# A change to a kernel

A Trainium2 kernel in Tile. Each change is traced through the code before it is run; then its result is given, and at the end why.

## The inputs

From the reference program:

~~~python
D_MODEL = 1024
BATCH = 1
SEQ = 256
DEPTH = 1
PLE_DIM = 256
HEAD_DIM = 64
D_MIX = D_MODEL
SB_HEADS = D_MIX // 2 // HEAD_DIM
RET_HEADS = D_MIX // 2 // HEAD_DIM
SB_WIDTH = SB_HEADS * HEAD_DIM
RET_WIDTH = RET_HEADS * HEAD_DIM
D_IN = 3 * SB_WIDTH + 4 * RET_WIDTH
Q_BLOCK = 128
RET_CHUNK = 128
ROPE_BASE = 10000.0
N_EXPERTS = 32
TOP_K = 4
D_EXPERT = D_MODEL
SWIGLU_LIMIT = 7.0
SWIGLU_ALPHA = 1.702
MOE_BLOCK = 128
EPS = 1e-6
DEPTH_2 = 2
CHUNK = 64
N_MIXERS = 2
N_LAYERS_A = (DEPTH_2 + 1) // 2
N_LAYERS_B = DEPTH_2 // 2
SGU_BLOCK = 128
SGU_WIDTH = 2 * D_MODEL
SGU_GROUPS = 16
SGU_GROUP_DIM = SGU_WIDTH // SGU_GROUPS
RWKV_HEAD_DIM = 64
RWKV_HEADS = D_MODEL // RWKV_HEAD_DIM
DECAY_LORA = 64
AAA_LORA = 64
MV_LORA = 32
GATE_LORA = 128
FFN_HIDDEN = 4 * D_MODEL
RMS_EPS = 1e-6
LN_EPS = 1e-5
GN_EPS = 64e-5
_drawn_inputs = setup_inputs
def setup_inputs(seed=0):
    out = dict(first_inputs(seed))
    for name, value in second_inputs(seed + 1).items():
        if name != "x":
            out[name + "_2"] = value
    return out
def setup_inputs(seed=0):
    import zlib
    import numpy as np
    out = dict(_drawn_inputs(seed))
    spreads = {}
    factors = {'sb_q_gain': 3.634,
     'sb_k_gain': 2.885,
     'b_up_gate': 5.627,
     'b_down': 6.476,
     'g_ple_norm': 8.0,
     'sgu_b_in_2': 6.988,
     'sgu_ln_g_2': 5.258,
     'sgu_ln_b_2': 8.0,
     'rwkv_w_lora_a_2': 8.0,
     'rwkv_w_lora_b_2': 8.0,
     'rwkv_a0_2': 7.311,
     'rwkv_k_k_2': 29.043,
     'rwkv_k_a_2': 5.419,
     'rwkv_ln_g_2': 6.317,
     'rwkv_ln_b_2': 28.106}
    for name, (base, spread) in spreads.items():
        noise = np.random.default_rng([zlib.crc32(name.encode()), seed]).standard_normal(out[name].shape)
        drawn = base * np.exp(spread * noise) if base else spread * noise
        out[name] = __import__('jax').numpy.asarray(drawn.astype(out[name].dtype))
    for name, factor in factors.items():
        out[name] = (out[name] * factor).astype(out[name].dtype)
    return out
~~~

## The kernel

This version passes the check below. Parts that the changes do not touch are left out, as marked.

~~~python
from contextlib import ExitStack
from itertools import chain
import numpy as np
import concourse.bass as bass
import concourse.tile as tile
from concourse import mybir
F32 = mybir.dt.float32
F32R = mybir.dt.float32r
BF16 = mybir.dt.bfloat16
I32 = mybir.dt.int32
U32 = mybir.dt.uint32
AF = mybir.ActivationFunctionType
ALU = mybir.AluOpType
AX = mybir.AxisListType
S = 256
D = 1024
KD = D // 128
NT = S // 128
EXP = 32
# ... lines 20 to 93 left out
    out, at = {}, 0
# ... lines 95 to 98 left out
def small_arrays(i):
    cols = np.concatenate([np.asarray(f(i)).reshape(n, 128) for _, n, f in col_layout()]).T
    rows = np.concatenate([np.asarray(f(i)).reshape(1, n) for _, n, f in row_layout()], axis=1)
    out = {"cols": cols, "rows": rows}
    for n, tables in enumerate(const_tables()):
        out[f"consts{n}"] = np.concatenate(list(tables.values()), axis=1)
    return {k: np.ascontiguousarray(v) for k, v in out.items()}
class Net:
    def __init__(self, tc, ctx, a):
        self.tc, self.nc, self.ctx, self.a = tc, tc.nc, ctx, a
        self.const = ctx.enter_context(tc.tile_pool(name="const", bufs=1))
        self.wp = ctx.enter_context(tc.tile_pool(name="wp", bufs=RING))
        self.res = ctx.enter_context(tc.tile_pool(name="res", bufs=1))
# ... lines 112 to 118 stand in the diff
    def pump(self):
        while self.queue:
            if self.queue[0][0] == "end":
                self.live.append((*self.queue.pop(0), None))
                continue
            room = next((r for r in self.rooms if r[1]), None)
# ... lines 125 to 128 left out
            if kind == "slot":
                self.slots.append(t)
# ... lines 131 to 133 left out
            self.live.append((kind, v, room))
# ... lines 135 to 137 left out
    def extend(self, pool, n):
        self.rooms.append([pool, n, n])
# ... lines 140 to 142 left out
    def get(self):
        _, v, room = self.live.pop(0)
        self.got.append(room)
        return v
# ... lines 147 to 157 left out
    def split(self, src, pool, tag, bufs, engine=None):
        shape = [128] + list(src.shape[1:])
        hi = pool.tile(shape, F32R, tag=tag + "h", name=tag + "h", bufs=bufs)
        lo = pool.tile(shape, F32R, tag=tag + "l", name=tag + "l", bufs=bufs)
        return self.split_to(src, hi, lo, engine)
    def split_to(self, src, hi, lo, engine=None):
        nc = self.nc
        nc.scalar.activation(out=hi, in_=src, func=AF.Copy)
        (engine or nc.vector).tensor_tensor(lo, src, hi.bitcast(F32), op=ALU.subtract)
# ... lines 167 to 170 left out
    def fill_one(self, engine=None):
        kind, w, _ = self.live[0]
# ... lines 173 to 178 left out
        self.half = 1 - self.half
# ... lines 180 to 182 left out
    def gran(self, ahead=True):
# ... lines 184 to 188 left out
    def granules(self, ctx, side="right"):
        if self.gp:
            return
        self.gp = ctx.enter_context(self.tc.tile_pool(name="gran", bufs=1, side=side))
# ... lines 193 to 202 left out
    def bank(self, tag, bufs, shape=(128, 512)):
# ... lines 204 to 206 left out
    def tp(self):
        return self.bank("tp", 2)
    def ms(self):
        return self.bank("ms", 2)
# ... lines 211 to 220 left out
    def col(self, name):
        o, n = self.coff[name]
        return self.ct[:, o : o + n]
# ... lines 224 to 227 left out
        at, width = offsets([(name, v.shape[1]) for name, v in const_tables()[n].items()])
# ... lines 229 to 234 left out
    def rstd(self, out, ssq, n, eps):
        nc = self.nc
        nc.vector.tensor_scalar(out, ssq, 1.0 / n, eps, op0=ALU.mult, op1=ALU.add)
        nc.scalar.activation(out=out, in_=out, func=AF.Sqrt)
        nc.vector.reciprocal(out=out, in_=out)
    def square(self, x, t, c):
        junk = self.small.tile([128, 512], BF16, tag="junk", name="junk", bufs=1)
        self.nc.scalar.activation(
            out=junk, in_=x[:, t, c * 512 : (c + 1) * 512], func=AF.Square, accum_out=self.ssq[:, t, c : c + 1]
        )
    def squares(self, x):
        self.ssq = self.small.tile([128, NT, 2], F32, tag="ssq", name="ssq")
        for t in range(NT):
            for c in range(2):
                self.square(x, t, c)
    def factors(self):
        ss = self.small.tile([128, NT], F32, tag="ss", name="ss")
        rs = self.small.tile([128, NT], F32, tag="rs", name="rs")
        self.nc.vector.tensor_tensor(ss, self.ssq[:, :, 0], self.ssq[:, :, 1], op=ALU.add)
        self.rstd(rs, ss, D, 1e-6)
        return rs
    def load_sqrt(self):
        d = self.small.tile([128, 1], F32, tag="sqrt", name="sqrt")
        self.nc.scalar.activation(out=d, in_=self.tab("ones")[:, 0:1], func=AF.Sqrt)
    def spread(self, rs, pool):
        nc = self.nc
        p = self.ms()
        for t in range(NT):
            d = self.small.tile([128, 128], F32, tag="diag", name="diag")
            nc.vector.tensor_scalar(d, self.tab("ident"), rs[:, t : t + 1], None, op0=ALU.mult)
            nc.tensor.matmul(p[:, t * 128 : (t + 1) * 128], self.tab("ones"), d, start=True, stop=True)
# ... lines 266 to 284 stand in the diff
        lo = pool.tile([128, KD, S], F32R, tag="xTl", name="xTl")
# ... lines 286 to 294 stand in the diff
                pp[t, c], [v[:, t * 128 : (t + 1) * 128] for v in xk], [v[:, 0, c * 512 : (c + 1) * 512] for v in w], k == 0, k == nk - 1
            )
        k0 = 0
        if begun:
            k0 = begun[0]
            begun[1](product)
        nxt = get(k0)
        for k in range(k0, nk - 2):
            w, xk, nxt = self.gran(), nxt, get(k + 1)
            for c in range(2):
                for t in range(NT):
# ... lines 306 to 315 stand in the diff
            for kk in range(2):
# ... lines 317 to 322 stand in the diff
        for k0 in range(0, KD, 4):
            for m0 in range(0, 4, 2):
                w = self.gran()
                order = [(m, kk) for m in range(2) for kk in range(4)] if k0 else [(m, kk) for kk in range(4) for m in range(2)]
                for m, kk in order:
                    k = k0 + kk
                    self.mm3(pp[m0 + m][:, :S], [v[:, kk, m * 128 : (m + 1) * 128] for v in w], [v[:, k] for v in x], k == 0, k == KD - 1)
                if k0:
                    for m in range(2):
                        finish(m0 + m, pp[m0 + m][:, :S])
                n = k0 // 2 + m0 // 2
                if n in after:
                    after[n]()
    def splitter(self, src, pool, bufs=3):
        return lambda k: self.split(src[:, k], pool, "xs", bufs)
    def add_to(self, x, scale=None):
        self.ssq = self.small.tile([128, NT, 2], F32, tag="ssq", name="ssq")
        self.load_sqrt()
        def finish(t, c, p):
            o = x[:, t, c * 512 : (c + 1) * 512]
            if scale is None:
                self.nc.vector.tensor_tensor(o, o, p, op=ALU.add)
            else:
                self.nc.vector.scalar_tensor_tensor(o, p, scale[:, t : t + 1], o, op0=ALU.mult, op1=ALU.add)
            self.square(x, t, c)
        return finish
    def mixers(self, x, xs, room):
        with ExitStack() as ctx, ExitStack() as early:
            self.granules(ctx, "left")
            mr = ctx.enter_context(self.tc.tile_pool(name="mxr", bufs=1))
            mp = early.enter_context(self.tc.tile_pool(name="mx", bufs=1, side="right"))
            def done():
                early.close()
                self.extend(room.enter_context(self.tc.tile_pool(name="more", bufs=1, side="right")), MORE)
            self._mixers(x, xs, mp, mr, done)
    def rope_tables(self, mp):
# ... lines 359 to 386 left out
        for nm, gname in (("rq", "rq_gain"), ("rk", "rk_gain")):
            tab = mp.tile([128, 2, NT, 64], F32, name="rope" + nm)
            for half in range(2):
                for i in range(2):
                    src = half if i == 0 else 1 - half
                    g = self.row(gname)[:, src * 32 : src * 32 + 32].unsqueeze(1).to_broadcast([128, NT, 32])
                    nc.vector.scalar_tensor_tensor(
                        tab[:, i, :, half * 32 : half * 32 + 32], sc[:, 1 - i], -1.0 if i and not half else 1.0, g, op0=ALU.mult, op1=ALU.mult
# ... lines 395 to 397 left out
    def _mixers(self, x, xs, mp, mr, done):
        nc = self.nc
        H, HD = 8, 64
        ident = self.tab("ident")
        flat = lambda v: v.rearrange("p h d -> p (h d)")
        z = mp.tile([128, H, 384], F32, name="z", tag="z")
        sp = mp.tile([128, H, 384], F32, name="sp", tag="sp")
        self.load_tables(1, mp)
        qT = xs.rearrange("p t (a s) -> p (t a) s", s=S).rearrange("p (m h) s -> p m h s", h=2)
# ... lines 407 to 413 stand in the diff
        rs_x = self.factors()
        rgT = mr.tile([128, 4, S], F32, name="rgT")
        raws, psum, T, V, rope = {}, {}, {}, {}, {}
        def chunk(nm):
            pp = psum[nm] = [self.acc() for t in range(NT)]
            for k0 in range(0, KD, 2):
                w = self.gran()
                for kk in range(2):
                    k = k0 + kk
                    for t in range(NT):
                        self.mm3(pp[t], [v[:, k, t * 128 : (t + 1) * 128] for v in xT], [v[:, kk] for v in w], k == 0, k == KD - 1)
                yield
        def heads(nm):
            pp = psum[nm]
            raw = mp.tile([128, NT, H, HD], F32, name="raw", tag="raw", bufs=3)
            ss = self.small.tile([128, NT * H], F32, tag="ssh", name="ssh")
            for t in range(NT):
                sq = mp.tile([128, H, HD], F32, name="sq", tag="sq", bufs=3)
                nc.scalar.activation(out=flat(sq), in_=pp[t], func=AF.Square, scale=rs_x[:, t : t + 1])
                nc.vector.tensor_reduce(out=ss[:, t * H : (t + 1) * H], in_=sq, axis=AX.X, op=ALU.add)
                nc.scalar.activation(out=flat(raw[:, t]), in_=pp[t], func=AF.Copy, scale=rs_x[:, t : t + 1])
                yield
            rs = self.small.tile([128, NT * H], F32, tag="rsh", name="rsh")
            self.rstd(rs, ss, HD, 1e-6)
            if nm[0] == "r":
                nc.vector.tensor_tensor(rs, rs, self.tab(nm + "_dec"), op=ALU.mult)
            r = raw.rearrange("p t h d -> p (t h) d")
            nc.gpsimd.tensor_tensor(r, r, rs.unsqueeze(2).to_broadcast([128, NT * H, HD]), op=ALU.mult)
# ... lines 442 to 457 left out
        def heads_T(nm):
            raw = raws[nm]
            out = T[nm] = qT if nm[1] == "q" else mp.tile([128, 4, S], F32, name="kT", tag="kT")
            for pr in range(0, 4, 2):
                pt = self.tp()
# ... lines 463 to 540 left out
        def gate(rsb):
            pp = [self.acc() for m in range(4)]
# ... lines 543 to 555 left out
        def normed(t):
# ... lines 557 to 559 left out
            rs = self.small.tile([128, H], F32, tag="grs", name="grs")
# ... lines 561 to 570 left out
        def yb_T():
            for pr in range(0, 4, 2):
                pt = self.tp()
# ... lines 574 to 586 left out
        self.together((4, chunk("rq")), (6, chain(heads_T("aq"), heads("ak"))))
        self.together((4, chunk("rk")), (12, chain(heads_T("ak"), sb_scores())), (5, heads("rq")))
# ... lines 589 to 593 left out
        self.together((4, gate(rsb)), (8, chain(sb_weights(0), sb_weights(4))))
        nc.scalar.activation(out=rgT, in_=rgT, func=AF.Silu)
        yb = mr.tile([128, NT, H, HD], F32, name="yb")
        scs = mp.tile([128, H, 384], F32, name="scs", tag="sp")
        catT = mr.tile([128, KD, S], F32, name="catT", tag="xTh")
        self.together((8, ret_scores()))
        self.load_sqrt()
        self.together((4, chain(ret_values(0), ret_values(1))))
        self.together((4, chain(sb_values(0), sb_values(2))), (6, chain(normed(0), normed(1))))
        done()
        halves = mr.tile([128, 4, 2, S], F32R, name="halves", tag="xTl")
        def get(k):
            if k == 4:
                yb_T()
            return self.split_to(catT[:, k], halves[:, k % 4, 0], halves[:, k % 4, 1])
        self.ssq = self.small.tile([128, NT, 2], F32, tag="ssq", name="ssq")
        def finish(t, c, p):
            o = x[:, t, c * 512 : (c + 1) * 512]
# ... lines 612 to 618 stand in the diff
        hT = tp_.tile([128, KD, S], F32, name="mhT")
        def evac(k, p):
            g = self.col("g_ffn")[:, k : k + 1]
            if k % 2:
# ... lines 623 to 629 stand in the diff
        gates = mp.tile([128, NT, EXP], F32, name="gates")
        mask = tp_.tile([128, NT, EXP], F32, name="mask")
        mask16 = tp_.tile([128, NT, EXP], BF16, name="mask16")
        rank = mp.tile([128, NT, EXP], F32, name="rank")
# ... lines 634 to 637 left out
        hot = tp_.tile([128, NT, 4, EXP], F32, name="hot")
        wr = self.wr.rearrange("p k e -> p (k e)")
        for t in range(NT):
            p = self.ms()
            for k in range(KD):
                nc.tensor.matmul(
                    p[:, :128], hT[:, k, t * 128 : (t + 1) * 128], wr[:, k * EXP : k * EXP + 128], start=k == 0, stop=k == KD - 1
                )
            nc.vector.scalar_tensor_tensor(lg[:, t], p[:, :EXP], rs[:, t : t + 1], self.row("b_router"), op0=ALU.mult, op1=ALU.add)
# ... lines 647 to 649 left out
        iota = self.tab("iota")[:, :EXP].unsqueeze(1).to_broadcast([128, 4, EXP])
        for t in range(NT):
            nc.vector.tensor_tensor(hot[:, t], iota, idf[:, t, 0:4].unsqueeze(2).to_broadcast([128, 4, EXP]), op=ALU.is_equal)
# ... lines 653 to 655 left out
        p = self.ms()
# ... lines 657 to 724 left out
    def onehot(self, slots, rs, engine=None):
        o = self.ma.tile([128, NT, 2, CAP], F32, name="oh", tag="oh")
        for i, (rank, e) in enumerate(slots):
            for t in range(NT):
                (engine or self.nc.gpsimd).tensor_scalar(
                    o[:, t, i], self.tab("iota"), rank[:, t, e : e + 1], rs[:, t : t + 1], op0=ALU.is_equal, op1=ALU.mult
                )
        return o.rearrange("p t i s -> p t (i s)")
    def gated_onehot(self, slots, gates, engine=None):
        g = self.ma.tile([128, NT, 2, CAP], F32, name="go", tag="go")
        for i, (rank, e) in enumerate(slots):
            for t in range(NT):
                (engine or self.nc.gpsimd).tensor_scalar(
                    g[:, t, i], self.tab("iota"), rank[:, t, e : e + 1], gates[:, t, e : e + 1], op0=ALU.is_equal, op1=ALU.mult
                )
        return g.rearrange("p t i s -> p t (i s)")
    def gather(self, o, xs, xeT):
        nc = self.nc
        for c in range(2):
            p = self.tp()
            for j in range(4):
                f0 = (4 * c + j) * 128
                for t in range(NT):
                    nc.tensor.matmul(p[:, j * 128 : (j + 1) * 128], xs[:, t, f0 : f0 + 128], o[:, t], start=t == 0, stop=t == NT - 1)
            g = self.col("g_ffn")[:, 4 * c : 4 * c + 4].unsqueeze(2).to_broadcast([128, 4, 128])
            nc.vector.tensor_tensor(xeT[:, 4 * c : 4 * c + 4], p.rearrange("p (j s) -> p j s", j=4), g, op=ALU.mult)
            yield
    def gate_T(self, go, goT):
        nc = self.nc
        p = self.tp()
        for t in range(NT):
            nc.tensor.transpose(p[:, t * 128 : (t + 1) * 128], go[:, t], self.tab("ident"))
        nc.scalar.activation(out=goT, in_=p[:, :S], func=AF.Copy)
        yield
    def slot_tiles(self):
        return self.ma.tile([128, KD, 128], F32, name="xeT", tag="xeT", bufs=2), self.ma.tile([128, S], F32, name="goT", tag="goT", bufs=2)
    def up(self, sel, xeT, pieces, between=()):
        nc = self.nc
        between = iter(between)
        banks = [self.acc() for _ in range(4)]
# ... lines 765 to 774 left out
        for _ in between:
# ... lines 776 to 783 left out
        for c in range(2):
# ... lines 785 to 787 left out
            nc.vector.tensor_scalar(g, banks[c], 7.0, None, op0=ALU.min)
            nc.scalar.activation(out=o, in_=g, func=AF.Sigmoid, scale=1.702)
            nc.vector.tensor_scalar(l, banks[2 + c], 7.0, -7.0, op0=ALU.min, op1=ALU.max)
# ... lines 791 to 793 left out
    def down(self, h, pieces):
        nc = self.nc
        hT = self.mp.tile([128, KD, 128], F32, name="hT", tag="hT")
        for c in range(2):
            p = self.tp()
            for j in range(4):
                nc.tensor.transpose(p[:, j * 128 : (j + 1) * 128], h[:, c * 512 + j * 128 :][:, :128], self.tab("ident"))
            nc.vector.tensor_copy(hT[:, 4 * c : 4 * c + 4].rearrange("p j s -> p (j s)"), p)
        banks = [self.acc() for _ in range(2)]
        for k in range(0, KD, 2):
            w = next(pieces)
            for kk in range(2):
                for c, p in enumerate(banks):
                    for i in range(2):
                        nc.tensor.matmul(
                            p[i * 64 : i * 64 + 64], hT[:, k + kk, i * CAP : (i + 1) * CAP], w[i][:, kk, c * 512 : (c + 1) * 512],
                            start=k + kk == 0, stop=k + kk == KD - 1,
                        )
        next(pieces)
        y = self.mp.tile([128, D], F32, name="y", tag="y")
        for c, p in enumerate(banks):
            nc.scalar.activation(out=y[:, c * 512 : (c + 1) * 512], in_=p, func=AF.Copy)
# ... lines 816 to 828 stand in the diff
            self.extend(room.enter_context(tc.tile_pool(name="rest", bufs=1, side="right")), REST)
            m1 = ctx.enter_context(tc.tile_pool(name="moe1", bufs=1))
            self.ma = ctx.enter_context(tc.tile_pool(name="moea", bufs=1))
            pair = lambda e: [(rank, e), (rank, e + 1)]
            with tc.tile_pool(name="moe0", bufs=1) as m0:
                steps = self.route(x, m1, m0)
                rank, gates, rs = next(steps)
                xeT, goT = self.slot_tiles()
                for _ in self.gather(self.onehot(pair(0), rs, nc.vector), xs, xeT):
                    pass
                next(steps)
            with tc.tile_pool(name="moeb", bufs=1) as mb:
                self.expert_biases(mb)
                go = self.gated_onehot(pair(0), gates)
                self.up_biases(m1, mb)
                first = self.down_biases(x, gates, mb)
                next(first)
            self.mp = ctx.enter_context(tc.tile_pool(name="moe", bufs=1))
# ... lines 847 to 856 stand in the diff
                    oh, go = self.onehot(pair(e + 2), rs), self.gated_onehot(pair(e + 2), gates)
                    between += [self.gather(oh, xs, nxt[0]), self.gate_T(go, nxt[1])]
                pieces = self.pair_pieces()
                sel = [self.sel16[:, e + i : e + i + 1] for i in range(2)]
                h = self.up(sel, xeT, pieces, chain(*between))
                wait = (self.down(h, pieces), goT)
                if nxt:
                    xeT, goT = nxt
                if e == 8:
                    self.withdraw()
                if e == 10:
                    room.close()
# ... lines 869 to 878 stand in the diff
            self.free()
            self.free()
            if n in (7, 11):
                yield None
    def overflow(self, x, xs, rank, gates, rs):
        nc, tc, a = self.nc, self.tc, self.a
        most = nc.values_load(self.most, min_val=0, max_val=S)
        with tc.If(most > CAP):
            with tc.tile_pool(name="ovf", bufs=1) as op, tc.For_i(0, EXP, 1) as e:
                re = op.tile([128, NT, 1], F32, name="re")
                ge = op.tile([128, NT, 1], F32, name="ge")
                se = op.tile([96, 1], BF16, name="se")
                nc.gpsimd.dma_start(out=re, in_=rank[:, :, bass.ds(e, 1)], allow_slow_non_contiguous=True)
                nc.gpsimd.dma_start(out=ge, in_=gates[:, :, bass.ds(e, 1)], allow_slow_non_contiguous=True)
                nc.gpsimd.dma_start(out=se, in_=self.sel16[:, bass.ds(e, 1)], allow_slow_non_contiguous=True)
                def pieces():
                    for n in range(12):
                        w = op.tile([128, PIECE], F32, tag="ow", name="ow")
                        src, nk = (a["w_up_gate"], 1) if n < 8 else (a["w_down"], 2)
                        r0 = n % 8 * nk * 128
                        w = w.rearrange("p (k n) -> p k n", k=nk)
                        nc.gpsimd.dma_start(
                            out=w, in_=src[0][bass.ds(e, 1), r0 : r0 + nk * 128].rearrange("a (k p) n -> p (a k) n", p=128)
                        )
                        yield w, w
                        if n in (7, 11):
                            yield None
                for base in range(CAP, S, 2 * CAP):
                    ps = pieces()
                    slots = []
                    for b in (base, base + CAP):
                        r = op.tile([128, NT, 1], F32, name="rb", tag="rb", bufs=2)
                        nc.gpsimd.tensor_scalar(r, re, -float(b), None, op0=ALU.add)
                        slots.append((r, 0))
                    xeT, goT = self.slot_tiles()
                    for _ in chain(self.gather(self.onehot(slots, rs), xs, xeT), self.gate_T(self.gated_onehot(slots, ge), goT)):
                        pass
                    for _ in self.combine(x, self.down(self.up([se, se], xeT, ps), ps), goT):
                        pass
    def ple_ahead(self, pool):
        nc, tc, a = self.nc, self.tc, self.a
        self.pe = pool.tile([128, NT, D], F32, name="pe")
        with tc.tile_pool(name="plea", bufs=1) as pp:
            p = pp.tile([128, NT, 256], F32, name="p")
            nc.gpsimd.dma_start(out=p, in_=a["p"][0, 0].rearrange("(t p) d -> p t d", p=128))
            pt = self.tp()
            for k in range(2):
                for t in range(NT):
                    nc.tensor.transpose(pt[:, (k * NT + t) * 128 :][:, :128], p[:, t, k * 128 : (k + 1) * 128], self.tab("ident"))
            pT = pp.tile([128, 2, S], F32, name="pT")
            nc.vector.tensor_copy(pT.rearrange("p k s -> p (k s)"), pt)
            w = self.get()
            for t in range(NT):
                for c in range(2):
                    b = self.ms()
# ... lines 934 to 937 left out
                    nc.vector.tensor_copy(self.pe[:, t, c * 512 : (c + 1) * 512], b)
            self.free()
    def ple(self, x):
        nc, tc, a = self.nc, self.tc, self.a
# ... lines 942 to 954 stand in the diff
                nc.scalar.activation(out=o, in_=b, func=AF.Sigmoid, scale=rs[:, t : t + 1])
                e = nc.gpsimd if t else nc.vector
# ... lines 957 to 969 stand in the diff
            nc.vector.tensor_tensor(rs2, rs, rs, op=ALU.mult)
            h = fp.tile([128, 32, S], F32, name="h1")
            for n in range(8):
                def finish(m, p):
# ... lines 974 to 981 stand in the diff
        self.se = res.tile([128, 16, 128], F32, name="sgu_e")
        with tc.tile_pool(name="sguw", bufs=1) as sp:
            ws = sp.tile([128, 16, 128], F32, name="ws")
            nc.gpsimd.dma_start(out=ws, in_=a["sgu_w_s_2"][0].rearrange("g i j -> i g j"))
            nc.vector.memset(ws[0:64, :, 64:128], 0.0)
            nc.gpsimd.dma_start(out=self.se, in_=a["sgu_b_s_2"][0:1].partition_broadcast(128).rearrange("p a g i -> p (a g) i"))
            for g in range(0, 16, 4):
                p = self.tp()
# ... lines 990 to 992 left out
            for g in range(0, 16, 4):
                p = self.ms()
                nc.tensor.matmul(p, self.tab("ones"), self.wsT[:, g : g + 4].rearrange("p g i -> p (g i)"), start=True, stop=True)
                for j in range(4):
                    nc.vector.scalar_tensor_tensor(
                        self.se[:, g + j], p[:, j * 128 : (j + 1) * 128], self.col("sgu_b")[:, g + j : g + j + 1], self.se[:, g + j],
# ... lines 999 to 1004 left out
            in_=self.a["sgu_b_in_2"][:, 2048:].partition_broadcast(128).rearrange("p a n -> p (a n)"),
        )
    def sgu(self, x):
        nc, tc, a = self.nc, self.tc, self.a
# ... lines 1009 to 1022 stand in the diff
                    nc.vector.bn_stats(out=st[:, t, c], in_=o)
            mv = sp.tile([128, NT, 2], F32, name="mv")
            rv = sp.tile([128, NT], F32, name="rv")
            for t in range(NT):
# ... lines 1027 to 1032 left out
            rsb = self.spread(rs, sp)
            for n in range(4):
                def finish(m, p):
                    m += 4 * n
                    z = sp.tile([128, S], F32, tag="gate", name="gate", bufs=3)
                    nc.vector.tensor_tensor(z, p, rsb, op=ALU.mult)
                    nc.scalar.activation(out=u[:, m], in_=z, func=AF.Gelu, bias=self.col("sgu_bu")[:, m : m + 1])
                self.chunk_W(xT, finish)
            def gated(g):
                p = self.ms() if g % 2 else self.tp()
                for t in range(NT):
                    nc.tensor.matmul(p[:, t * 128 : (t + 1) * 128], v[:, t, g * 128 : (g + 1) * 128], self.wsT[:, g], start=True, stop=True)
                s = sp.tile([128, NT, 128], F32, tag="gate", name="gate", bufs=3)
                nc.vector.scalar_tensor_tensor(
                    s, p[:, :S].rearrange("p (t i) -> p t i", t=NT), self.col("sgu_g")[:, g : g + 1],
                    self.se[:, g].unsqueeze(1).to_broadcast([128, NT, 128]), op0=ALU.mult, op1=ALU.add,
                )
                nc.vector.tensor_tensor(u[:, g], u[:, g], s.rearrange("p t i -> p (t i)"), op=ALU.mult)
                return self.split(u[:, g], sp, "xs", 3)
            ahead = [gated(0), gated(1)]
            def get(k):
# ... lines 1054 to 1060 stand in the diff
            self._rwkv(x, rp, gc, ctx)
        self.give(7)
    def _rwkv(self, x, rp, gc, ctx):
        nc, tc, a = self.nc, self.tc, self.a
        NCH, C, HP = 4, 64, 8
        ident = self.tab("ident")
        small, col = self.small, self.col
        mm = nc.tensor.matmul
        left, right, late = ExitStack(), ExitStack(), ExitStack()
# ... lines 1070 to 1081 left out
        tiles = [self.scratch() for _ in range(7)]
# ... lines 1083 to 1087 left out
        rm2 = right.enter_context(tc.tile_pool(name="rm2", bufs=1, side="right"))
        rm = left.enter_context(tc.tile_pool(name="rm", bufs=1))
# ... lines 1090 to 1094 left out
        lo = rm.tile([128, 2 * S], F32, name="lo")
# ... lines 1096 to 1104 left out
        mu = col("mu")
        rs = self.factors()
        diag = []
        for t in range(NT):
            diag.append(small.tile([128, 128], F32, tag="diag", name="diag"))
            nc.vector.tensor_scalar(diag[t], ident, rs[:, t : t + 1], None, op0=ALU.mult)
# ... lines 1111 to 1113 left out
        def halves(ks, to, engine):
            hi, rest = to[0][:, ks], to[1][:, ks]
            nc.scalar.activation(out=hi, in_=xm[:, ks], func=AF.Copy)
            engine.tensor_tensor(rest, xm[:, ks], hi.bitcast(F32), op=ALU.subtract)
        def ready(k):
            mixed(1, k)
            halves(slice(k, k + 1), xA, nc.vector)
        def evac(k, p):
            nc.scalar.activation(out=hT[:, k, 1:], in_=p, func=AF.Copy, scale=col("nmix")[:, 8 + k : 9 + k])
# ... lines 1123 to 1129 stand in the diff
        nc.vector.tensor_tensor(
            bonus, self.tab("bsel").unsqueeze(1).to_broadcast([128, HP, 2]), col("r_k").unsqueeze(2).to_broadcast([128, HP, 2]), op=ALU.mult
        )
        nc.gpsimd.memset(lo, 0.0)
# ... lines 1134 to 1138 left out
        def gate_mix(k):
            nc.scalar.activation(out=xg[:, k], in_=xx[:, k], func=AF.Copy, scale=mu[:, 40 + k : 41 + k])
            nc.gpsimd.tensor_tensor(xg[:, k], xg[:, k], hT[:, k, 1:], op=ALU.add)
        def lora_a():
            p = self.ms()
# ... lines 1144 to 1149 left out
            nc.scalar.activation(out=lo[64:128, S:], in_=p[64:128, :S], func=AF.Copy)
            nc.scalar.activation(out=lo[0:64, :S], in_=p[0:64, :S], func=AF.Tanh)
        def lora_b(m):
            p = self.acc()
            mm(p, lb[:, m * 128 : (m + 1) * 128], lo, start=True, stop=True)
            nc.scalar.activation(out=cum[:, m], in_=p[:, :S], func=AF.Sigmoid, bias=col("w0")[:, m : m + 1])
            nc.scalar.activation(out=kka[:, m], in_=p[:, S:], func=AF.Sigmoid, bias=col("a0")[:, m : m + 1])
# ... lines 1157 to 1169 left out
        squares = {}
        def key(m, p):
            if m % 2 == 0:
                squares[m] = rm2.tile([128, 2, S], F32, name="sqk", tag="sqk", bufs=4)
# ... lines 1174 to 1195 left out
        def half(n, f):
# ... lines 1197 to 1339 left out
        def factors(i):
            f = tiles[1][:, 1024 + i % 2 * 512 :][:, :512].rearrange("p (m s) -> p m s", m=2)
            nc.gpsimd.tensor_tensor(f, r[:, 2 * i : 2 * i + 2], k2[:, 2 * i : 2 * i + 2], op=ALU.mult)
            for j in range(2):
                g, m = (2 * i + j) // 4, (2 * i + j) % 4
                for c in range(NCH):
                    o = c * 8 + m * 2
                    mm(pb[g * 64 : g * 64 + 64, o : o + 2], f[:, j, c * C : (c + 1) * C], bonus[:, 2 * i + j], start=True, stop=True)
# ... lines 1348 to 1411 left out
        def maps(c):
            br, be = blk[c % 2], blk[2 + c % 2]
            last = c == NCH - 1
# ... lines 1415 to 1429 left out
            def total(g, j0):
# ... lines 1431 to 1433 left out
                for j in range(2):
                    m = 4 * g + j0 + j
                    kt = kz[:, 1 + m * NCH + c]
                    lo, hi = (kt, sel) if g == 0 else (sel, kt)
# ... lines 1438 to 1479 left out
        def normed(c, h0=0, n=8):
# ... lines 1481 to 1484 left out
            rs = small.tile([128, 8], F32, tag="grs", name="grs")
# ... lines 1486 to 1498 left out
        def turned(c):
            p = self.tp()
            for j in range(4):
                nc.tensor.transpose(p[:, j * 128 : (j + 1) * 128], Y[:, c, j * 128 : (j + 1) * 128], ident)
            p4 = p.rearrange("p (j g t) -> p g j t", j=4, g=2)
            for g in range(2):
                nc.scalar.activation(out=yT[:, 4 * g : 4 * g + 4, c * C : (c + 1) * C], in_=p4[:, g], func=AF.Copy)
            yield
        first, out = maps(0), values_out()
        for _ in range(2):
            next(first)
        for _ in range(4):
# ... lines 1511 to 1522 left out
        before = normed(c - 1)
# ... lines 1524 to 1526 left out
        xp = ctx.enter_context(tc.tile_pool(name="ro", bufs=1))
        xs = [[xp.tile([128, S], F32R, name=f"xs{k}{i}") for i in range(2)] for k in range(KD)]
        def operand(k, t, engine=None):
            ts = slice(t * 128, t * 128 + 128)
            return self.split_to(yT[:, k, ts], *[v[:, ts] for v in xs[k]], engine)
        ahead = 3
        for _ in range(2):
            self.fill_one(nc.gpsimd)
        self.together((2, before))
        for k in range(ahead):
            operand(k, 0, nc.gpsimd)
        w = [self.grans.pop(0) for _ in range(2)]
        last = [normed(c, h0, 4) for h0 in (0, 4)]
        self.together((4, last[0]))
        self.fill_one(nc.gpsimd)
        w.append(self.grans.pop(0))
        self.together((4, last[1]))
        def begun(product):
            for t in range(NT):
                if t:
                    self.together((1, turned(c - 1)), (1, turned(c)))
                    for k in range(ahead):
                        operand(k, t)
                for k in range(ahead):
                    for n in range(2):
                        product(t, n, k, w[k], xs[k])
        def get(k):
# ... lines 1554 to 1560 stand in the diff
            first = first[0] if first else 0
            steps += [(first + (1 - first) * i / n, j) for i in range(n)]
        for _, j in sorted(steps):
            next(streams[j][1])
# ... lines 1565 to 1567 left out
    def final(self, x, out):
        nc = self.nc
        rs = self.factors()
        for c in range(2):
            cs = slice(c * 512, (c + 1) * 512)
            nc.vector.scalar_tensor_tensor(x[:, 0, cs], x[:, 0, cs], rs[:, 0:1], self.fg[:, cs], op0=ALU.mult, op1=ALU.mult)
            nc.scalar.activation(out=x[:, 1, cs], in_=x[:, 1, cs], func=AF.Copy, scale=rs[:, 1:2])
# ... lines 1575 to 1577 left out
def pieces_T(w, nk=2):
    return [("T", w[r : r + nk * 128].rearrange("(k p) n -> p k n", p=128)) for r in range(0, w.shape[0], nk * 128)]
# ... lines 1580 to 1603 left out
def all_pieces(a):
# ... lines 1605 to 1609 left out
    ffn = [pieces_C(a["ffn_w1_2"][i], "W") + pieces_T(a["ffn_w2_2"][i]) for i in range(2)]
# ... lines 1611 to 1617 left out
def network(tc, a, out):
    with ExitStack() as ctx, tc.manual_schedule():
# ... lines 1620 to 1625 left out
        with ExitStack() as gc:
            with ExitStack() as c:
                mx = c.enter_context(tc.tile_pool(name="moex", bufs=1))
                xs = mx.tile([128, NT, D], F32, name="xs")
# ... lines 1630 to 1641 left out
            with tc.tile_pool(name="fin", bufs=1) as fp:
# ... lines 1643 to 1660 left out
~~~

## The check

Each version is built for the chip and then run in the instruction-level simulator with its race detector on. The run must end, and the outputs must be finite and agree with the reference within bounds. A version can fail by a data race, a semaphore race, a deadlock, NaN or inf, wrong values, a read of memory that it has not written, or a refusal by the build. The simulator fills memory that was never written with NaN and refuses most reads of bytes that still belong to an earlier tile. Tile gives a tile its slot at its first write; tiles of one tag take their slots in the order in which the code first writes them, while other ready work may be reordered; a deadlock over slots is found when the kernel is built. The race detector takes semaphore waits and drains, with what follows from them, as order. Queue order serves between TensorE's matmuls and transposes, except in the row-tile case below; on another engine it does not order a compute instruction's write after an earlier compute instruction's read, whatever the distance. It also counts as data races, when nothing orders them, two engines on one PSUM bank and 32-partition quadrant, reads included; two matmuls from different row tiles of one tiling mode into one bank and quadrant; and two Pool instructions in which different Q7 cores both read or both write the same 16 partitions, the cores being counted from each operand's start partition. A wait on an engine's compute instruction covers its earlier compute instructions. Most reads of SBUF or PSUM bytes last written under another tensor's name are refused, padding included.

## Change 1, to the kernel above

~~~diff
--- before.py
+++ after.py
@@ -112,7 +112,7 @@
         self.small = ctx.enter_context(tc.tile_pool(name="small", bufs=2))
         self.ps = ctx.enter_context(tc.tile_pool(name="ps", bufs=1, space=bass.MemoryType.PSUM))
         self.queue, self.live, self.slots, self.rooms = [], [], [], [[self.wp, RING, RING]]
-        self.gp, self.grans, self.half, self.got = None, [], 0, []
+        self.gp, self.grans, self.half, self.got, self.ahead = None, [], 0, [], None
     def stream(self, pieces):
         self.queue += pieces
         self.pump()
@@ -266,19 +266,27 @@
         out = pool.tile([128, S], F32, tag="rsb", name="rsb")
         nc.scalar.activation(out=out, in_=p[:, :S], func=AF.Copy)
         return out
-    def to_T(self, x, evac, scale=None):
-        banks = [self.tp(), self.tp(), self.ms(), self.ms()]
+    def turn(self, x, n, scale=None):
+        banks = [self.ms(), self.ms()] if n else [self.tp(), self.tp()]
         for i, pt in enumerate(banks):
-            for n in range(2):
+            for j in range(2):
                 for t in range(NT):
-                    o, v = pt[:, (n * NT + t) * 128 :][:, :128], x[:, t, (4 * n + i) * 128 :][:, :128]
+                    o, v = pt[:, (j * NT + t) * 128 :][:, :128], x[:, t, (4 * n + 2 * j + i) * 128 :][:, :128]
                     if scale:
                         self.nc.tensor.matmul(o, v, scale[t], start=True, stop=True)
                     else:
                         self.nc.tensor.transpose(o, v, self.tab("ident"))
-        for n in range(2):
+        return banks
+    def turned(self, banks, n, evac):
+        for j in range(2):
             for i, pt in enumerate(banks):
-                evac(4 * n + i, pt[:, n * S : (n + 1) * S])
+                evac(4 * n + 2 * j + i, pt[:, j * S : (j + 1) * S])
+    def turn_ahead(self, x):
+        self.ahead = self.turn(x, 0)
+    def halves_T(self, x, evac):
+        banks, self.ahead = self.ahead or self.turn(x, 0), None
+        self.turned(banks, 0, evac)
+        return lambda: self.turned(self.turn(x, 1), 1, evac)
     def to_T3(self, x, gain, pool):
         nc = self.nc
         hi = pool.tile([128, KD, S], F32R, tag="xTh", name="xTh")
@@ -286,9 +294,8 @@
         def evac(k, p):
             nc.scalar.activation(out=hi[:, k], in_=p, func=AF.Copy, scale=gain[:, k : k + 1])
             nc.vector.scalar_tensor_tensor(lo[:, k], p, gain[:, k : k + 1], hi[:, k].bitcast(F32), op0=ALU.mult, op1=ALU.subtract)
-        self.to_T(x, evac)
-        return hi, lo
-    def proj_T(self, get, nk, finish, begun=None):
+        return (hi, lo), self.halves_T(x, evac)
+    def proj_T(self, get, nk, finish, begun=None, then=None):
         pp = {(t, c): self.acc() for c in range(2) for t in range(NT)}
         def product(t, c, k, w, xk):
             self.mm3(
@@ -306,10 +313,12 @@
                     product(t, c, k, w, xk)
         last = [(nk - 2, self.gran(), nxt), (nk - 1, self.gran(False), get(nk - 1))]
         for t, c, n in ((0, 0, 0), (1, 0, 0), (0, 1, 0), (0, 0, 1), (1, 0, 1), (1, 1, 0), (0, 1, 1), (1, 1, 1)):
+            if then and n and t and c:
+                then()
             product(t, c, *last[n])
             if n:
                 finish(t, c, pp[t, c])
-    def chunk_T(self, x):
+    def chunk_T(self, x, after={}):
         pp = [self.acc() for t in range(NT)]
         for k0 in range(0, KD, 2):
             w = self.gran()
@@ -317,6 +326,8 @@
                 k = k0 + kk
                 for t in range(NT):
                     self.mm3(pp[t], [v[:, k, t * 128 : (t + 1) * 128] for v in x], [v[:, kk] for v in w], k == 0, k == KD - 1)
+                if k in after:
+                    after[k]()
         return pp
     def chunk_W(self, x, finish, after={}):
         pp = [self.acc() for m in range(4)]
@@ -407,7 +418,8 @@
         nc.gpsimd.memset(qT, 0.0)
         sbq = mp.tile([128, 1], F32, name="sbq")
         nc.vector.tensor_scalar(sbq, self.col("sbq"), 0.125, None, op0=ALU.mult)
-        xT = self.to_T3(x, self.col("g_mix"), mr)
+        xT, late = self.to_T3(x, self.col("g_mix"), mr)
+        late()
         self.fill()
         self.load_sqrt()
         self.squares(x)
@@ -612,7 +624,7 @@
             nc.vector.tensor_tensor(o, o, p, op=ALU.add)
             self.square(x, t, c)
             nc.gpsimd.tensor_copy(xs[:, t, c * 512 : (c + 1) * 512], o)
-        self.proj_T(get, KD, finish)
+        self.proj_T(get, KD, finish, then=lambda: self.turn_ahead(x))
     def route(self, x, mp, tp_):
         nc = self.nc
         ident = self.tab("ident")
@@ -623,7 +635,7 @@
                 nc.scalar.activation(out=hT[:, k], in_=p, func=AF.Copy, scale=g)
             else:
                 nc.vector.tensor_scalar(hT[:, k], p, g, None, op0=ALU.mult)
-        self.to_T(x, evac)
+        self.halves_T(x, evac)()
         rs = mp.tile([128, NT], F32, name="mrs")
         nc.vector.tensor_copy(rs, self.factors())
         lg = tp_.tile([128, NT, EXP], F32, name="lg")
@@ -816,13 +828,13 @@
         return y
     def combine(self, x, y, goT):
         nc = self.nc
-        for t in range(NT):
-            for c in range(2):
+        for c in range(2):
+            for t in range(NT):
                 p = self.ms()
                 nc.tensor.matmul(p, goT[:, t * 128 : (t + 1) * 128], y[:, c * 512 : (c + 1) * 512], start=True, stop=True)
                 o = x[:, t, c * 512 : (c + 1) * 512]
                 nc.vector.tensor_tensor(o, o, p, op=ALU.add)
-            yield
+                yield
     def moe(self, x, xs, room, opened, aside={}):
         nc, tc, a = self.nc, self.tc, self.a
         with ExitStack() as ctx:
@@ -847,10 +859,12 @@
             wait = None
             for e in range(0, EXP, 2):
                 between = [] if e else [self.gate_T(go, goT)]
-                if wait:
-                    between.append(self.combine(x, *wait))
+                if e + 2 == EXP:
+                    for _ in self.combine(x, *wait):
+                        pass
+                    self.overflow(x, xs, rank, gates, rs)
                 else:
-                    between.append(first)
+                    between.append(self.combine(x, *wait) if e else first)
                 nxt = None
                 if e + 2 < EXP:
                     nxt = self.slot_tiles()
@@ -869,10 +883,12 @@
                     opened()
                 if e in aside:
                     aside[e]()
-            for _ in self.combine(x, *wait):
-                pass
+            last = self.combine(x, *wait)
+            for _ in range(3):
+                next(last)
+            self.turn_ahead(x)
+            next(last)
             self.fill()
-            self.overflow(x, xs, rank, gates, rs)
     def pair_pieces(self):
         for n in range(12):
             yield self.get(), self.get()
@@ -942,13 +958,10 @@
         with ExitStack() as ctx:
             pp = ctx.enter_context(tc.tile_pool(name="ple", bufs=1))
             self.granules(ctx)
-            xT = self.to_T3(x, self.col("g_ple"), pp)
+            xT, late = self.to_T3(x, self.col("g_ple"), pp)
             self.fill()
-            self.load_sqrt()
-            self.squares(x)
-            rs = self.factors()
-            self.ssq = self.small.tile([128, NT, 2], F32, tag="ssq", name="ssq")
             gate = pp.tile([128, NT, D], F32, name="gate")
+            rs = None
             def finish(t, c, b):
                 cs = slice(c * 512, (c + 1) * 512)
                 o = gate[:, t, cs]
@@ -957,13 +970,23 @@
                 e.tensor_tensor(o, o, self.pe[:, t, cs], op=ALU.mult)
                 nc.vector.tensor_tensor(x[:, t, cs], x[:, t, cs], o, op=ALU.add)
                 self.square(x, t, c)
-            self.proj_T(lambda k: [v[:, k] for v in xT], KD, finish)
-    def ffn(self, x, gain):
+            def get(k):
+                nonlocal rs
+                if k == 1:
+                    late()
+                if k == 2:
+                    self.load_sqrt()
+                    self.squares(x)
+                    rs = self.factors()
+                    self.ssq = self.small.tile([128, NT, 2], F32, tag="ssq", name="ssq")
+                return [v[:, k] for v in xT]
+            self.proj_T(get, KD, finish, then=lambda: self.turn_ahead(x))
+    def ffn(self, x, gain, then=None):
         nc, tc = self.nc, self.tc
         with ExitStack() as ctx:
             fp = ctx.enter_context(tc.tile_pool(name="ffn", bufs=1))
             self.granules(ctx)
-            xT = self.to_T3(x, gain, fp)
+            xT, late = self.to_T3(x, gain, fp)
             self.fill()
             rs = self.factors()
             rs2 = fp.tile([128, NT], F32, name="rs2")
@@ -974,8 +997,8 @@
                     r = fp.tile([128, S], F32, tag="relu", name="relu", bufs=3)
                     nc.scalar.activation(out=r, in_=p, func=AF.Relu)
                     nc.vector.tensor_tensor(h[:, 4 * n + m], r, r, op=ALU.mult)
-                self.chunk_W(xT, finish)
-            self.proj_T(self.splitter(h, fp), 32, self.add_to(x, rs2))
+                self.chunk_W(xT, finish, {} if n else {0: late})
+            self.proj_T(self.splitter(h, fp), 32, self.add_to(x, rs2), then=then)
     def sgu_consts(self, res):
         nc, tc, a = self.nc, self.tc, self.a
         self.wsT = res.tile([128, 16, 128], F32, name="wsT")
@@ -1009,14 +1032,14 @@
         with ExitStack() as ctx:
             sp = ctx.enter_context(tc.tile_pool(name="sgu", bufs=1))
             self.granules(ctx)
-            xT = self.to_T3(x, self.col("nmix")[:, 0:8], sp)
+            xT, late = self.to_T3(x, self.col("nmix")[:, 0:8], sp)
             self.fill()
             rs = self.factors()
             u = sp.tile([128, 16, S], F32, name="u")
             v = sp.tile([128, NT, 2048], F32, name="v")
             st = sp.tile([128, NT, 4, 6], F32, name="st")
             for c in range(4):
-                for t, p in enumerate(self.chunk_T(xT)):
+                for t, p in enumerate(self.chunk_T(xT, {} if c else {1: late})):
                     o = v[:, t, c * 512 : (c + 1) * 512]
                     nc.vector.scalar_tensor_tensor(o, p, rs[:, t : t + 1], self.vb[:, c], op0=ALU.mult, op1=ALU.add)
                     nc.scalar.activation(out=o, in_=o, func=AF.Gelu)
@@ -1054,7 +1077,7 @@
                 if k + 2 < 16:
                     ahead.append(gated(k + 2))
                 return ahead.pop(0)
-            self.proj_T(get, 16, self.add_to(x))
+            self.proj_T(get, 16, self.add_to(x), then=lambda: self.turn_ahead(x))
     def rwkv(self, x, gc):
         with ExitStack() as ctx:
             rp = ctx.enter_context(self.tc.tile_pool(name="rk", bufs=1))
@@ -1123,7 +1146,9 @@
             nc.gpsimd.tensor_tensor(xx[:, k], hT[:, k, :S], hT[:, k, 1:], op=ALU.subtract)
             if k > 1:
                 ready(k - 2)
-        self.to_T(x, evac, diag)
+        banks = [self.turn(x, n, diag) for n in range(2)]
+        for n in range(2):
+            self.turned(banks[n], n, evac)
         for k in (6, 7):
             ready(k)
         nc.vector.tensor_scalar(ka1, col("k_a"), -1.0, 1.0, op0=ALU.mult, op1=ALU.add)
@@ -1554,7 +1579,7 @@
             for t in range(NT):
                 operand(k, t)
             return xs[k]
-        self.proj_T(get, KD, self.add_to(x), (ahead, begun))
+        self.proj_T(get, KD, self.add_to(x), (ahead, begun), lambda: self.turn_ahead(x))
     def together(self, *streams):
         steps = []
         for j, (n, _, *first) in enumerate(streams):
~~~

### Trace

1. The hunks, in order.
- `__init__`: adds `self.ahead = None`.
- `to_T` becomes `turn`/`turned`/`turn_ahead`/`halves_T`: half 0 into two "tp" banks, half 1 into two "ms" banks, new column indices.
- `to_T3` returns `(hi, lo)` and a closure for half 1; `proj_T` gains `then`.
- `proj_T` tail: `then()` before product (1,1,1).
- `chunk_T`: `after[k]` hook.
- `_mixers`: `late()` at once; `then=turn_ahead(x)`.
- `route`: `halves_T(x, evac)()`.
- `combine`: loops swapped, four yields instead of two.
- `moe`: at e=30, `combine` drained and `overflow` moved before `up`; the tail calls `turn_ahead` between steps 3 and 4.
- `ple`: `late`, `squares`, `factors` move into `get`; `then`.
- `ffn`, `sgu`: `late` hooks, `then`.
- `_rwkv`: both `turn` calls, then both `turned`; `then`.

2. Indices of `turn`. Bank i, slot j holds column block `4*n + 2*j + i`, at columns `(j*NT + t)*128`. For n=0: bank 0 holds k=0,2 and bank 1 holds k=1,3. For n=1: k=4,6 and 5,7. `turned` evacuates `pt[:, j*S:(j+1)*S]` under the same index, in order 0..7. Every write is a transpose or a `start=True, stop=True` matmul, so no accumulation is open across them. Half 0 reads `x[:, t, 0:512]` only.

3. Is `x[:, :, 0:512]` final when `then()` runs? The tail order gives `finish(0,0)` at entry 4 and `finish(1,0)` at entry 5; `then` fires only at entry 8, `(1, 1, 1)`. Both c=0 updates precede it, and `finish(1,1)` writes columns 512:1024. In the `moe` tail, three `next(last)` cover (c0,t0), (c0,t1), (c1,t0); the fourth writes `x[:, 1, 512:]`. Four yields match four `next` calls.

4. Who consumes `self.ahead`? mixers → `route`; moe tail → `ple`; `ple` → the next `to_T3`; `sgu` and `rwkv` → `ffn`. `_rwkv` calls `self.turn(x, n, diag)` directly. `ffn` defaults to `then=None`, so by the printed lines nothing is pending there. The calls in `network` are left out.

5. Can held "tp" slots block? `tp` has two slots and `turn_ahead` takes both until the next evacuation. Between mixers and `route`'s `halves_T` the printed lines take no `tp`; `gather` comes after `next(steps)`. After the moe tail come `next(last)` (an `ms` bank) and `fill`; `overflow`, which takes `tp`, now stands before. `sgu_consts` and `ple_ahead` take `tp`, but their call sites are left out. `turn(x, 1)` takes both `ms` slots and `turned` releases them inside the same closure. No cycle follows from what is printed.

6. Is half 1 written before its readers?
- `ple`: `get(0)`, then trip k=0 evaluates `get(1)`, calling `late()`; k=4 is first multiplied four trips later.
- `ffn`: `chunk_W` n=0: k0=0, m0=0 uses k=0..3, hook index `0//2 + 0//2 = 0` calls `late`; k0=4 follows.
- `sgu`: `after[1]` runs after k=1; k=4 comes at k0=4.
`hi`/`lo` blocks 4..7 all have their writer earlier in program order.

7. `ple`'s `rs`. `get(2)` runs on trip k=1. `squares(x)` reads the old x, since every `finish` is in the tail. `finish` reads the enclosing `rs`, rebound through `nonlocal`, so it sees the tile. A fresh `ssq` is then filled by `finish`, as before.

8. `combine` inside `between`. It gives two more yields; `up` has `for _ in between:` after its loop over k, which drains them. Each (t, c) is still added once. For e=2..28, `combine(wait)` covers pairs 0..26; e=30 covers pair 28 directly; the tail covers pair 30.

9. `overflow` at its new place: which tiles are live across the `If`? On trip e=28, `nxt = self.slot_tiles()` is filled by `gather` and `gate_T` inside `up`, then `xeT, goT = nxt`. These pair-30 tiles are written before the `If` and read after it: `self.up(sel, xeT, ...)` at e=30 and `combine(x, *wait)` in the tail. Previously `overflow` came when nothing of these tags was live.

10. Slot count for "xeT" and "goT", `bufs=2`. Main loop: pair p uses alternate slots. At e=30 the pair-28 `xeT` was released after `up` at e=28, and the pair-28 `goT` after the direct `combine`. So one slot is free and one is held by pair 30. The body runs `range(CAP, S, 2*CAP)`; `onehot`'s `[128, NT, 2, CAP]` flattens to 128 columns in `gather`, so CAP=64, giving bases 64 and 192: two `slot_tiles()` calls. Base 64 takes the free slot. Base 192 needs another; the pair-30 slot cannot be released inside the block, because its readers come after it. The base-64 slot is released when its readers finish: `up` for `xeT`, `combine` for `goT`. Both are earlier in program order within the body and neither depends on base-192 work.

11. Does that reuse close a cycle? Base-192 `gather` writes `xeT` on VectorE after base-64 `up` matmuls, which precede it on TensorE. Base-192 `gate_T` writes `goT` on ScalarE after base-64 `combine` matmuls; those need `y`, written by ScalarE copies in `down`, which are earlier on that queue. Every wait points backward in program order. One slot serves the body, and the pair-30 bytes are not written under another name.

12. Other tags across the `If`. "oh"/"go" of pair 30 were consumed at e=28. "y" of pair 28 was consumed by the drained `combine`; "hT" in `down`. No `acc`, `tp` or `ms` bank is open, `self.ahead` being None. Ring pieces for pair 30 stay live in `wp`, while the body uses its own "ow" tag. The "ovf" pool was opened inside the same `ctx` before, with the same moe pools open, so its space is unchanged by the printed lines.

13. Values when the block runs. Its contributions to x are additions, made before pair 30's instead of after; only rounding order changes. `gather` reads `xs`, which is not updated. `turn_ahead` in the tail now sees x with the overflow included, which step 3 requires.

14. Engines on PSUM. ScalarE and VectorE both read `p` in `to_T3`'s `evac`; the VectorE operation reads `hi[:, k]`, written by the ScalarE one, and the next ScalarE read goes to the other bank. The Trainium skill, PSUM — Partial Sum Buffer, warns that two engines on one bank and quadrant collide even for reads; k and k+2 share a bank and a tile, and Tile's same-bank tracking orders them. No new operand kind appears: transposes still write fp32 to PSUM from SBUF.

15. Weighing. No printed line yields a certain fault. The riskiest new access is the body of `overflow` taking "xeT"/"goT" slots while the pair-30 tiles are held across the `If`; `bufs=2` in `slot_tiles` and the drained `combine` before it leave one slot, which step 11 shows is enough. Second is the `tp` hold of step 5, where call sites are left out; a fault in either would show as a deadlock at build. The forecast is a pass.

Verdict before the run: it passes the check (chance of passing: 62 in 100).

### Result

The version deadlocked.

~~~text
DeadlockException: Deadlock detected!
Tile xeT_5214 (needed by I-5188, BassTileConditionalBlock from kernel.py::902) is waiting for a slot of tag 'xeT' (without tag= or offset=, a tile's tag is its name) of pool 'moea' (bufs=2); only 1 of that tag's slots is held (by xeT_4925), but this control-flow block can't start until as many are free as its body uses.
If the tiles on a line above must be live at the same time, raise bufs= for their tag or give some of them another tag.
  line 1682, in kernel: with tile.TileContext(nc) as tc:
~~~

## Trying a fix

The control-flow block, at kernel.py line 902, is the `tc.If` of `overflow`. Its body calls `slot_tiles()` for bases 64 and 192, so it asks for both of the two "xeT" slots before it may start. `xeT_4925` must be the pair-30 tile: trip e=28 filled it and the `up` of trip e=30, after the block, reads it. The change set this off by moving `overflow` there. Steps 10 and 11 counted one slot handed on inside the body, but the demand is taken at block entry. "goT" has the same count: two asked, one held by pair 30. The body must ask for one of each. Taking both tiles once before `for base` does so without space, and keeps the new place, which the tail's `turn_ahead` needs.

~~~diff
--- before.py
+++ after.py
@@ -920,4 +920,5 @@
                         if n in (7, 11):
                             yield None
+                xeT, goT = self.slot_tiles()
                 for base in range(CAP, S, 2 * CAP):
                     ps = pieces()
@@ -927,5 +928,4 @@
                         nc.gpsimd.tensor_scalar(r, re, -float(b), None, op0=ALU.add)
                         slots.append((r, 0))
-                    xeT, goT = self.slot_tiles()
                     for _ in chain(self.gather(self.onehot(slots, rs), xs, xeT), self.gate_T(self.gated_onehot(slots, ge), goT)):
                         pass
~~~

The body now uses one "xeT" and one "goT", and one slot of each is free beside pair 30. Base 192 rewrites the same tiles after the matmuls of base 64, an order that Tile tracks, and each tile is wholly rewritten. No space is added. The other body tags should be free, since pair 28 is drained. What remains is a later deadlock over the "tp" banks held by `turn_ahead`, where calls are left out. A pass is likelier than not. Chance of passing: 77 in 100.

The patched version passed the check.

The pass confirms that the block can start beside the held pair-30 tiles; it was not run on a chip. The patch cures the fault, although no run tested the "goT" half alone. Base 192 now writes the same `xeT` and `goT` as base 64, after the readers of base 64, which stand before its `gather` and `gate_T` in the code in any case. "The body must ask for one of each" is too strict: the message also allows a larger `bufs=` or other tags.

## Why change 1 failed

Before the change, `overflow` followed the last `combine`, and no tile of these tags was live there, so the same body with its two `slot_tiles()` calls found every slot free.

On a chip. The build stops while the instructions are being ordered, so no program exists and nothing reaches a chip.

The trace in hindsight. Steps 9 and 10 found the place and counted correctly: one slot held by pair 30, one free, two `slot_tiles()` calls in the body. The error begins in step 10 with "Base 64 takes the free slot": the block cannot start, so base 64 takes nothing. It ends in step 11 with "One slot serves the body". Step 11's "Every wait points backward in program order" is false too: the block waits at entry for the slot of pair 30, whose readers come after the block. The trace assumed, without checking, that slots inside `tc.If` are only asked for tile by tile, as in straight-line code. It looked for cycles only among the body's instructions and did not ask what the block needs in order to start.

Step 15 repeated the error with "which step 11 shows is enough". One slot is enough only in the patched version, whose body asks for one. Its sentence "No printed line yields a certain fault" is false as well: the moved `overflow` call yields the deadlock.

The second suspicion, the "tp" slots held by `turn_ahead`, is not a fault in the check: the patched version keeps those calls and passes.

To carry over. When tiles are live across a control-flow block such as `tc.If`, whether a change moved the block, its body or the tiles' uses, compare for each tag the slots free at entry with the slots used in the whole body by tiles that are first written there. Here the body's two "xeT" tiles needed both slots free at entry, although the second is written only after the readers of the first.
